# A change to a kernel

A Trainium2 kernel in Tile. Each change is traced through the code before it is run; then its result is given, and at the end why.

## The inputs

From the reference program:

~~~python
D_MODEL = 1024
BATCH = 1
SEQ = 1024
DEPTH = 1
LRU_HEADS = 16
LRU_HEAD_DIM = 64
D_LRU = LRU_HEADS * LRU_HEAD_DIM
SC_GROUPS = 8
SC_GROUP_DIM = 64
D_SC = SC_GROUPS * SC_GROUP_DIM
D_MIX = D_LRU + D_SC
D_IN = 2 * D_LRU + 3 * D_SC
LRU_CONV_WIDTH = 4
SC_CONV_WIDTH = 3
RG_C = 8.0
D_FF = 3 * D_MODEL
FFN_CONV_WIDTH = 3
EPS = 1e-6
MLA_HEADS = 4
QK_NOPE_DIM = 128
QK_ROPE_DIM = 64
QK_DIM = QK_NOPE_DIM + QK_ROPE_DIM
V_HEAD_DIM = 128
Q_LORA_RANK = 512
KV_LORA_RANK = 256
MLA_WIDTH = MLA_HEADS * V_HEAD_DIM
ROPE_THETA = 10000.0
Q_BLOCK = 128
POOL_WINDOWS = (2, 4, 8, 16)
POOL_GROUPS = len(POOL_WINDOWS)
POOL_WIDTH = D_MODEL - MLA_WIDTH
POOL_GROUP_DIM = POOL_WIDTH // POOL_GROUPS
MIX_WIDTH = MLA_WIDTH + POOL_WIDTH
IN_SPLITS = (Q_LORA_RANK, KV_LORA_RANK, QK_ROPE_DIM, MLA_WIDTH, POOL_WIDTH, POOL_WIDTH)
IN_WIDTH = sum(IN_SPLITS)
RMS_EPS = 1e-6
LN_EPS = 1e-5
_drawn_inputs = setup_inputs
def setup_inputs(seed=0):
    out = dict(first_inputs(seed))
    for name, value in second_inputs(seed + 1).items():
        if name != "x":
            out[name + "_2"] = value
    return out
def setup_inputs(seed=0):
    import zlib
    import numpy as np
    out = dict(_drawn_inputs(seed))
    spreads = {}
    factors = {'norm1_g': 3.446,
     'lru_ba': 8.0,
     'lru_bx': 8.0,
     'norm2_g': 5.073,
     'final_g': 2.819,
     'q_norm_g_2': 8.0,
     'kv_norm_g_2': 8.0,
     'pool_scale_2': 3.38,
     'ln_b_2': 2.869}
    for name, (base, spread) in spreads.items():
        noise = np.random.default_rng([zlib.crc32(name.encode()), seed]).standard_normal(out[name].shape)
        drawn = base * np.exp(spread * noise) if base else spread * noise
        out[name] = __import__('jax').numpy.asarray(drawn.astype(out[name].dtype))
    for name, factor in factors.items():
        out[name] = (out[name] * factor).astype(out[name].dtype)
    return out
~~~

## The kernel

This version passes the check below. Parts that the changes do not touch are left out, as marked.

~~~python
import math
from contextlib import ExitStack
import numpy as np
import concourse.bass as bass
import concourse.tile as tile
from concourse import mybir
from concourse._compat import with_exitstack
F32 = mybir.dt.float32
F32R = mybir.dt.float32r
BF16 = mybir.dt.bfloat16
I32 = mybir.dt.int32
AF = mybir.ActivationFunctionType
ALU = mybir.AluOpType
ADD, SUB, MUL, MAX = ALU.add, ALU.subtract, ALU.mult, ALU.max
PSUM = bass.MemoryType.PSUM
DRAM = bass.MemoryType.DRAM
P = 128
S = 1024
D = 1024
NT = 8
NU = 23
NU_LATE = 35
# ... lines 23 to 36 left out
def turn_parts(e):
    x = (2.0 ** e / (2 * math.pi)) % 1.0
    parts = []
    for s in (12, 24, 36):
        q = round(x * 2.0 ** s) / 2.0 ** s
        parts.append(q)
        x -= q
    return parts
@with_exitstack
def kernel_body(ctx: ExitStack, tc: tile.TileContext, I, out):
    nc = tc.nc
    V, A, G, PE, SY = nc.vector, nc.scalar, nc.gpsimd, nc.tensor, nc.sync
    cp = ctx.enter_context(tc.tile_pool(name="cp", bufs=1))
    dp = ctx.enter_context(tc.tile_pool(name="dp", bufs=1, space=DRAM))
    pools = {}
    def open_pool(nm, space=bass.MemoryType.SB):
        pools[nm] = tc.alloc_tile_pool(name=nm, bufs=1, space=space, reuse_waits="tile")
    def close_pool(nm):
        pools.pop(nm).release()
    count = [0]
    sizes = {"U": NU}
    def U(nm, dt=F32, shape=(P, 1024)):
        count[0] += 1
        return pools["u"].tile(list(shape), dt, name=f"{nm}_{count[0]}", tag="U", bufs=sizes["U"])
# ... lines 61 to 78 stand in the diff
    def f(ap):
        return ap.bitcast(F32)
    def split(src, nm, shape=(P, 1024), E=V):
        hi = U(nm + "h", F32R, shape)
        lo = U(nm + "l", F32R, shape)
        A.copy(hi, src)
        E.tensor_tensor(lo, src, f(hi), SUB)
        return hi, lo
    def products(ps, terms, first=True, last=True):
        n = len(terms)
        for j, (l, r) in enumerate(terms):
            PE.matmul(ps, lhsT=l, rhs=r, start=(first and j == 0), stop=(last and j == n - 1),
                      skip_group_check=not first)
    def three(l, r, li, ri):
        return [(l[0][li], r[0][ri]), (l[0][li], r[1][ri]), (l[1][li], r[0][ri])]
    cst = cp.tile([P, N_CST], F32, name="cst")
    ident = cst[:, 0:P]
# ... lines 96 to 101 left out
    sp8 = cp.tile([P, 8], F32, name="sp8")
    nsp8 = cp.tile([P, 8], F32, name="nsp8")
    open_pool("u")
# ... lines 105 to 111 stand in the diff
        SY.dma_start(t, ap.partition_broadcast(P))
        return t
    A.dma_start(cst, I["cst"])
# ... lines 115 to 121 left out
    def vec_load():
        r_lru = I["lru_conv_w"][0].rearrange("j (c p) -> (j c) p", p=P)
        SY.dma_start(rows[0:32, 0, :], r_lru)
        for j, nm in enumerate(("lru_conv_b", "lru_ba", "lru_bx", "lru_lambda")):
            dst, src = rows[32 + 8 * j:40 + 8 * j, 0, :], I[nm][0].rearrange("(c p) -> c p", p=P)
            if nm == "lru_bx":
                SY.dma_start(dst[:, 0:64], src[:, 64:128])
                SY.dma_start(dst[:, 64:128], src[:, 0:64])
            else:
                SY.dma_start(dst, src)
        SY.dma_start(rows[64:76, 0, :], I["sc_conv_w"][0].rearrange("j (c p) -> (j c) p", p=P))
        SY.dma_start(rows[76:80, 0, :], I["q_norm_g_2"].rearrange("(c p) -> c p", p=P))
        SY.dma_start(rows[80:82, 0, :], I["kv_norm_g_2"].rearrange("(c p) -> c p", p=P))
        SY.dma_start(rows[82:86, 0, :], I["pool_scale_2"].rearrange("(c p) -> c p", p=P))
        r_ffn = I["ffn_conv_w"][0].rearrange("j (c p) -> (j c) p", p=P)
# ... lines 137 to 143 stand in the diff
        A.copy(vec[:, 0:86], ps[:, 0:86])
        A.copy(fvec[:, 0:72], ps[:, 128:200])
        A.copy(fvec[:, 72:144], ps[:, 256:328])
# ... lines 147 to 150 left out
        A.activation(t[2], t[1], AF.Exp, scale=-1.0)
# ... lines 152 to 166 left out
    def vcol(k):
        return vec[:, k:k + 1]
# ... lines 169 to 172 left out
    def later(d, fn):
        due.setdefault(now[0] + d, []).append(fn)
    def tick():
        now[0] += 1
        for fn in due.pop(now[0], ()):
            fn()
    def drain():
        while due:
            tick()
    ORDER = (1, 6, 2, 7, 5, 4, 3)
    GROUP = {1: "x", 2: "x", 6: "y", 7: "y", 4: "y", 5: "z", 3: "z"}
    FIRST = (1, 6, 5)
    Hop = {}
    class Pair:
        def __init__(self, ap, c0, c1, nm, done):
# ... lines 188 to 222 stand in the diff
                self.ps[g] = PB(self.nm)
            w, h = self.op.pop(m), Hop[m]
            terms = []
            for k in range(4):
                terms += [(w[:, 0, k], h[:, 0, k]), (w[:, 0, k], h[:, 1, k]), (w[:, 1, k], h[:, 0, k])]
            products(self.ps[g], terms, m in FIRST, True)
        def evac(self, m):
            ps = self.ps[GROUP[m]]
            n0, n1 = slice(0, 512), slice(512, 1024)
            if m == 1:
                self.z = U(self.nm + "z"), U(self.nm + "z")
            za, zb = self.z
            if m == 1:
                A.copy(zb[:, n0], ps)
# ... lines 237 to 249 stand in the diff
                self.done(*z)
    class Pairs:
        AHEAD = 5
        def __init__(self, pairs):
            self.pairs = pairs
# ... lines 255 to 268 stand in the diff
                    p, m = self.prep_seq[0]
                    p.prep_hi(m)
                p, m = self.prep_seq[self.n_prep]
                p.prep_lo(m)
# ... lines 273 to 291 stand in the diff
                self.step()
                if self.n_prod == len(self.seq) - 4 and near_end is not None:
                    near_end()
            p, m = self.seq[-1]
            p.evac(m)
# ... lines 297 to 304 left out
    class Norm:
        def __init__(self, gB, inplace, keep):
            self.gB, self.inplace, self.keep, self.st, self.raw = gB, inplace, keep, {}, {}
            Hop.clear()
        def a(self, t):
            xn = U("xn")
            ss = small("ss", 4, 4)
            self.st[t] = (xn, ss)
            A.activation(xn, X[t], AF.Square, accum_out=ss[:, 0:1])
            A.activation(ss[:, 1:2], ss[:, 0:1], AF.Sqrt, scale=1.0 / D, bias=eps[:, 0:1])
            V.reciprocal(ss[:, 2:3], ss[:, 1:2])
            if self.keep is not None and not self.inplace:
                SY.dma_start(self.keep[t], X[t])
        def b(self, t, N=None):
            N = N or G
            xn, ss = self.st[t]
            inv, tmp, v = ss[:, 2:3], ss[:, 3:4], ss[:, 0:1]
            N.tensor_scalar(v, v, 1.0 / D, RMS_EPS, MUL, ADD)
            N.tensor_tensor(tmp, inv, v, MUL)
            N.tensor_tensor(tmp, tmp, inv, MUL)
            N.tensor_scalar(tmp, tmp, -0.5, 1.5, MUL, ADD)
            N.tensor_tensor(inv, tmp, inv, MUL)
            dst = X[t] if self.inplace else xn
            V.scalar_tensor_tensor(dst, X[t], inv, self.gB, MUL, MUL)
            if self.inplace:
                SY.dma_start(self.keep[t], dst)
# ... lines 331 to 342 stand in the diff
                A.copy(Hop[m][:, 0, :, sl], src)
                V.tensor_tensor(Hop[m][:, 1, :, sl], src, f(Hop[m][:, 0, :, sl]), SUB)
# ... lines 345 to 561 stand in the diff
    GY_d = [dp.tile([P, S], F32, name=f"GY{e}") for e in range(24)]
    R_d = [dp.tile([P, D], F32, name=f"R{t}") for t in range(NT)]
    R2_d = [dp.tile([P, D], F32, name=f"Q{t}") for t in range(NT)]
    gwt = {}
    LOW, HIGH = slice(0, 64), slice(64, 128)
    def gate_weights_load():
        t = gwt["raw"] = U("gates", F32, (P, 8, P))
        for nm, cols in (("lru_wa", (LOW, HIGH)), ("lru_wx", (HIGH, LOW))):
            w = I[nm][0].rearrange("(c two) i j -> two i c j", two=2)
            for rows_, half, col in zip((LOW, HIGH), (0, 1), cols):
                SY.dma_start(t[rows_, :, col], w[half])
    def stacked(src, rows_, hi, lo=None):
        other = HIGH if rows_ == LOW else LOW
        lo_t = hi if lo is None else lo
        A.copy(hi[rows_], src[rows_])
        V.tensor_tensor(lo_t[other], src[rows_], f(hi[rows_]), SUB)
        if lo is not None:
            A.copy(hi[other], src[rows_])
            V.tensor_tensor(lo[rows_], src[rows_], f(hi[rows_]), SUB)
    def store(dst, t):
        later(2, lambda: SY.dma_start(dst, t))
    def lru_pair(c):
        st = {}
        def conv_0(zx, zg):
            st["xc"] = U("xc")
            A.activation(st["xc"], zx, AF.Identity, bias=vcol(32 + c), scale=lw(3, c))
            gw = U("gw", F32R, (P, 4, P))
            for j, r in enumerate((LOW, HIGH)):
                stacked(gwt["raw"][:, c, :], r, gw[:, 2 * j], gw[:, 2 * j + 1])
            st["gw"] = gw
# ... lines 592 to 595 left out
            st["ge"] = zg
        def cut(j):
            t = U("xs", F32R)
# ... lines 599 to 617 stand in the diff
            a, b = st["a"], st["b"] = U("a"), U("b")
            A.activation(b, r, AF.Tanh, scale=sp8[:, c:c + 1])
            A.activation(a, r, AF.Exp, scale=nsp8[:, c:c + 1])
            A.activation(r, a, AF.Square)
            V.scalar_tensor_tensor(b, r, 1.0, b, ADD, MUL)
        def lru_3():
            A.activation(st["b"], st["b"], AF.Sqrt)
        def lru_4():
# ... lines 626 to 628 left out
            G.tensor_tensor(i, i, st.pop("ge"), MUL)
            store(Y_d[c], i)
            st.clear()
        def done(zx, zg):
            later(1, lambda: conv_0(zx, zg))
            later(2, lambda: (tap(zx, 1), gelu(zg)))
            later(3, lambda: tap(zx, 2))
# ... lines 636 to 646 stand in the diff
        st = {}
        def mul(zc, zs):
            V.tensor_tensor(zc, zc, zs, MUL)
            st["v"] = zc
        def tap_0():
            st["o"] = U("sco")
            A.activation(st["o"], st["v"], AF.Copy, scale=vcol(64 + 2 * 4 + c))
        def tap(j):
            o, v = st["o"], st["v"]
            V.scalar_tensor_tensor(o[:, j:], v[:, :S - j], vcol(64 + (2 - j) * 4 + c), o[:, j:], MUL, ADD)
# ... lines 657 to 663 left out
    def b_pair(c):
        def out(z, j):
            V.tensor_tensor(z, z, sc_t.pop(c + j), MUL)
            store(Y_d[8 + c + j], z)
        def done(z0, z1):
            later(1, lambda: out(z0, 0))
            later(2, lambda: out(z1, 1))
        return Pair(w_in, 2048 + c * P, 2048 + (c + 1) * P, f"wb{c}", done)
# ... lines 672 to 678 stand in the diff
    NF = 24
    def ff_pair(fi):
        st = {}
# ... lines 682 to 689 left out
        def mul():
            V.tensor_tensor(st["u"], st["u"], st["g"], MUL)
            store(GY_d[fi], st["u"])
            st.clear()
        def done(zg, zu):
            later(1, lambda: tap_0(zu, NF, "u"))
            later(2, lambda: (tap_0(zg, 0, "g"), tap(zu, NF, "u", 1)))
            later(3, lambda: tap(zu, NF, "u", 2))
            later(4, lambda: tap(zg, 0, "g", 1))
            later(5, lambda: tap(zg, 0, "g", 2))
            later(6, gelu)
# ... lines 701 to 707 stand in the diff
    GA_d = [dp.tile([P, S], F32, name=f"GA{h}") for h in range(4)]
    LQ_d = [dp.tile([P, S], F32, name=f"LQ{j}") for j in range(4)]
    LKV_d = [dp.tile([P, S], F32, name=f"LKV{j}") for j in range(2)]
    KR_d = dp.tile([P, S], F32, name="KR")
    pw_t = {}
    def pool_weights():
        t = U("pw", F32, (P, 4, P))
        SY.dma_start(t, I["pool_w_2"].rearrange("g c d -> c g d"))
        later(6, lambda: pw_t.update(w=split(t, "pw", (P, 4, P))))
    def pool_pair(g):
        st = {}
        def level(lvl):
            u, w = st["u"], 2 ** lvl
            if lvl == 0:
                src, o = u, U("us")
            else:
                src = st["o"]
                o = U("us")
            A.copy(o[:, 0:w], src[:, 0:w])
            V.tensor_tensor(o[:, w:], src[:, w:], src[:, :S - w], ADD)
            st["o"] = o
        def mean():
            o, u, w = st["o"], st["u"], 2 ** (g + 1)
            V.tensor_tensor(o[:, 0:w], o[:, 0:w], cst[:, 130:130 + w], MUL)
            V.tensor_scalar(o[:, w:], o[:, w:], 1.0 / w, None, MUL)
            V.tensor_tensor(o, o, u, SUB)
# ... lines 734 to 747 stand in the diff
            st["u"], st["gb"] = zu, zg
            later(1, lambda: A.activation(zg, zg, AF.Silu))
# ... lines 750 to 753 left out
            later(g + 6, product)
            later(g + 8, fin)
        return Pair(w_in2, 1344 + g * P, 1856 + g * P, f"wu{g}", done)
    def low_pair(store_d, j, c0, nm):
# ... lines 758 to 760 left out
        return Pair(w_in2, c0 + j * P, c0 + (j + 1) * P, nm, done)
# ... lines 762 to 771 left out
    def kr_load():
        raw = U("wkr", F32, (P, 8, P))
        src = w_in2[:, 768:832].rearrange("(k p) c -> p k c", p=P)
        SY.dma_start(raw[:, :, 0:64], src)
        SY.dma_start(raw[:, :, 64:128], src)
# ... lines 777 to 794 stand in the diff
    sd = dp.tile([32, S], F32, name="sin_d")
    nd = dp.tile([32, S], F32, name="nsin_d")
    def angles():
        pos = I["positions_2"]
# ... lines 799 to 804 left out
        for j, fn in enumerate(steps):
            later(4 + j, fn)
    def angles_2(pi, w, w2):
        ang, c, n, acc = (w[:, j, :] for j in range(4))
        q1, q2, fin, _ = (w2[:, j, :] for j in range(4))
# ... lines 810 to 814 left out
        steps.append(begin)
        def part(e, first):
            m = MAGIC * 2.0 ** e
            V.tensor_scalar(c, ang, m, None, ADD)
            V.tensor_scalar(c, c, m, None, SUB)
            V.tensor_tensor(ang, ang, c, SUB)
            V.tensor_scalar(n, c, 2.0 ** -e, None, MUL)
            ka, kb, kc = turn_parts(e)
            V.tensor_scalar(q1, n, ka, None, MUL)
            V.tensor_scalar(q2, q1, MAGIC, None, ADD)
            V.tensor_scalar(q2, q2, MAGIC, None, SUB)
            V.tensor_tensor(q1, q1, q2, SUB)
            V.scalar_tensor_tensor(q1, n, kb, q1, MUL, ADD)
            V.scalar_tensor_tensor(q1, n, kc, q1, MUL, ADD)
            if first:
                V.tensor_copy(acc, q1)
            else:
                V.tensor_tensor(acc, acc, q1, ADD)
        for e in (19, 7, -5):
            steps.append(lambda e=e: part(e, e == 19))
        def end():
            V.scalar_tensor_tensor(acc, ang, 1.0 / (2 * math.pi), acc, MUL, ADD)
            V.tensor_scalar(q2, acc, MAGIC, None, ADD)
            V.tensor_scalar(q2, q2, MAGIC, None, SUB)
            V.tensor_tensor(acc, acc, q2, SUB)
            V.tensor_scalar(n, acc, 0.25, None, ADD)
            V.tensor_scalar(q2, n, MAGIC, None, ADD)
            V.tensor_scalar(q2, q2, MAGIC, None, SUB)
            V.tensor_tensor(n, n, q2, SUB)
            TP = 2 * math.pi * (1 - 2.0 ** -22)
            A.activation(q1, acc, AF.Sin, scale=TP)
            A.activation(c, n, AF.Sin, scale=TP)
            V.tensor_scalar(fin, q1, -1.0, None, MUL)
        steps.append(end)
        def out():
            for q in range(4):
                sl = slice(32 * q, 32 * q + 32)
                SY.dma_start(cd[:, q * 256:(q + 1) * 256], c[sl, :])
                SY.dma_start(sd[:, q * 256:(q + 1) * 256], q1[sl, :])
                SY.dma_start(nd[:, q * 256:(q + 1) * 256], fin[sl, :])
        steps.append(out)
        return steps
    def start():
        for t in range(2):
            X[t] = U(f"x{t}")
            SY.dma_start(X[t], I["x"][0, t * P:(t + 1) * P, :])
        gB = g_bcast(I["norm1_g"][0, :], "g1")
        for t in range(2, 4):
            X[t] = U(f"x{t}")
            SY.dma_start(X[t], I["x"][0, t * P:(t + 1) * P, :])
        mix.load(2)
        for t in range(4, NT):
            X[t] = U(f"x{t}")
            SY.dma_start(X[t], I["x"][0, t * P:(t + 1) * P, :])
# ... lines 869 to 879 stand in the diff
    drain()
    out1.run(ffn, False, R_d)
    later(30, angles)
    ffn.run(out2.begin)
    drain()
    out2.run(second, True, R2_d)
    later(2, pool_weights)
    kr = {}
# ... lines 888 to 896 stand in the diff
    R3_d = [dp.tile([P, D], F32, name=f"RR{t}") for t in range(NT)]
    LQ, LKV, KR, GA = {}, {}, {}, {}
    QN, QT, KN, VV = {}, {}, {}, []
    w_uq = I["w_uq_2"].rearrange("(k p) c -> p k c", p=P)
    w_ukv = I["w_ukv_2"]
    def mm_rows(ps, y, w, t, halves=(0, 1)):
        for n in halves:
            terms = []
            li = (slice(None), slice(t * P, (t + 1) * P))
            ri = (slice(None), slice(n * 512, (n + 1) * 512))
            for e in range(len(y)):
                terms += three(y[e], w[e], li, ri)
            products(ps[:, n * 512:(n + 1) * 512], terms)
    def fetch(nm, src):
        t = U(nm)
        SY.dma_start(t, src)
        return t
    def low_norm(store, n, gk, width, nm):
# ... lines 915 to 920 left out
        parts = split(acc, nm)
        def sums():
            ps = PS("lss")
            for h in range(2):
                hs = slice(h * 512, (h + 1) * 512)
                products(ps[:, hs], [(ones_r, x[:, hs]) for x in parts])
            later(1, lambda: fin(ps))
# ... lines 928 to 992 left out
    def q_rope_load(p):
        raw = U("wqr", F32, (P, 4, P))
        for j in range(2):
            c0 = (2 * p + j) * 192 + 128
            SY.dma_start(raw[:, :, 64 * j:64 * j + 64], w_uq[:, :, c0:c0 + 64])
        return raw
    def q_rope(p, raw):
        w = split(raw, "wqr", (P, 4, P))
        ps = PS("qr")
        for n in range(2):
            terms = []
# ... lines 1004 to 1008 left out
    def q_rope_fin(a, b, p):
        hi, lo = split(rotate_2(a, b), "qr")
# ... lines 1011 to 1014 left out
    def q_nope_load(p):
        raw = U("wqn", F32, (P, 2, 4, P))
# ... lines 1017 to 1020 left out
    def q_nope(p, raw):
        w = split(raw, "wqn", (P, 2, 4, P))
        for j in range(2):
            ps = PS("qn")
            for n in range(2):
                terms = []
# ... lines 1027 to 1031 left out
    def keys_values():
        w = [split(t, "wkv") for t in wkv_raw]
        def kn(h):
            ps = PS("kn")
            for n in range(2):
                terms = []
# ... lines 1038 to 1043 left out
        for t2 in range(4):
# ... lines 1045 to 1047 left out
            for j in range(2):
                t = 2 * t2 + j
                terms = []
# ... lines 1051 to 1090 left out
    def attention(kn):
        N = 32
        sm_t, pt_t, ya, wo, Rt = {}, {}, {}, {}, {}
        def scores(n):
# ... lines 1095 to 1097 left out
            for b in range(2):
                ks = (slice(None), slice(b * 512, (b + 1) * 512))
                terms = three(QN[h], KN[h], qs, ks)
# ... lines 1101 to 1113 left out
        def turn(n):
            s, _ = sm_t.pop(n)
# ... lines 1116 to 1122 left out
            hi = pt[:, :, (n % 2) * P:(n % 2 + 1) * P]
            lo = pt[:, :, 256 + (n % 2) * P:256 + (n % 2 + 1) * P]
            A.copy(hi, v)
            V.tensor_tensor(lo, v, f(hi), SUB)
        def values(j):
# ... lines 1128 to 1130 left out
            terms = []
            for k in range(8):
                li = (slice(None), k, slice(h * P, (h + 1) * P))
                vh, vl = VV[0][li], VV[1][li]
                ph, pl = pt[:, k, 0:256], pt[:, k, 256:512]
# ... lines 1136 to 1148 left out
        for n in range(N + 3):
# ... lines 1150 to 1175 left out
            if n == N - 2:
                gB, bB = g_bcast(I["ln_g_2"][0, :], "lng"), g_bcast(I["ln_b_2"][0, :], "lnb")
# ... lines 1178 to 1181 left out
    def last_product(t, ya, wo, Rt, gB, bB):
# ... lines 1183 to 1186 left out
        last = t >= NT - 2
# ... lines 1188 to 1196 left out
        st = small("lst", 8, 2)
# ... lines 1198 to 1238 left out
    for nm in ("h", "u", "p"):
# ... lines 1240 to 1259 left out
~~~

## The check

Each version is built for the chip and then run in the instruction-level simulator with its race detector on. The run must end, and the outputs must be finite and agree with the reference within bounds. A version can fail by a data race, a semaphore race, a deadlock, NaN or inf, wrong values, a read of memory that it has not written, or a refusal by the build. The simulator fills memory that was never written with NaN and refuses most reads of bytes that still belong to an earlier tile. Tile gives a tile its slot at its first write; tiles of one tag take their slots in the order in which the code first writes them, while other ready work may be reordered; a deadlock over slots is found when the kernel is built.

## Change 1, to the kernel above

~~~diff
--- before.py
+++ after.py
@@ -61,18 +61,15 @@
     def HT(nm, dt=F32R, shape=(P, 8, 512)):
         count[0] += 1
         return pools["h"].tile(list(shape), dt, name=f"{nm}_{count[0]}", tag="H", bufs=4)
-    def HB(nm):
+    def HB(nm, shape=(P, 2, 4, 512)):
         count[0] += 1
-        return pools["b"].tile([P, 2, 4, 512], F32R, name=f"{nm}_{count[0]}", tag="HB", bufs=3)
-    def YR(nm):
-        count[0] += 1
-        return pools["b"].tile([P, 3, 1024], F32, name=f"{nm}_{count[0]}", tag="YR", bufs=4)
+        return pools["b"].tile(list(shape), F32R, name=f"{nm}_{count[0]}", tag="HB", bufs=3)
     def PS(nm):
         count[0] += 1
-        return pools["p"].tile([P, 1024], F32, name=f"{nm}_{count[0]}", tag="ps", bufs=sizes["PS"])
+        return pools["p"].tile([P, 1024], F32, name=f"{nm}_{count[0]}", tag="ps", bufs=4)
     def PB(nm):
         count[0] += 1
-        return pools["p"].tile([P, 512], F32, name=f"{nm}_{count[0]}", tag="pb", bufs=4)
+        return pools["p"].tile([P, 512], F32, name=f"{nm}_{count[0]}", tag="pb", bufs=8)
     def small(nm, w, bufs=1, dt=F32):
         count[0] += 1
         return cp.tile([P, w], dt, name=f"{nm}_{count[0]}", tag=nm, bufs=bufs)
@@ -105,7 +102,6 @@
     open_pool("h")
     open_pool("b")
     open_pool("p", PSUM)
-    sizes["PS"] = 2
     X = [None] * NT
     def g_bcast(ap, nm):
         t = U(nm)
@@ -137,7 +133,7 @@
         SY.dma_start(rows[0:72, 1, :], r_ffn[0:72, :])
         SY.dma_start(rows[0:72, 2, :], r_ffn[72:144, :])
     def vec_setup():
-        ps = PS("vecps")
+        ps = PB("vecps")
         PE.transpose(ps[:, 0:86], rows[0:86, 0, :], ident[0:86, 0:86])
         PE.transpose(ps[:, 128:200], rows[0:72, 1, :], ident[0:72, 0:72])
         PE.transpose(ps[:, 256:328], rows[0:72, 2, :], ident[0:72, 0:72])
@@ -188,35 +184,33 @@
             self.ap, self.cols, self.nm, self.done = ap, (c0, c1), nm, done
             self.op, self.ps = {}, {}
         def load(self):
-            self.raw = []
-            for j, c0 in enumerate(self.cols):
-                t = U(self.nm, F32, (P, 8, P))
-                SY.dma_start(t, self.ap[:, c0:c0 + P].rearrange("(k p) c -> p k c", p=P))
-                self.raw.append(t)
+            k0, k1 = (self.ap[j * 512:(j + 1) * 512, :] for j in range(2))
+            def quarter(half, j):
+                return half[:, self.cols[j]:self.cols[j] + P].rearrange("(k p) c -> p k c", p=P)
+            self.qa = quarter(k0, 0), quarter(k1, 0)
+            a = U(self.nm + "a", F32, (P, 2, 4, P))
+            SY.dma_start(a.rearrange("p h k c -> p (h k) c"),
+                         self.ap[:, self.cols[0]:self.cols[0] + P].rearrange("(k p) c -> p k c", p=P))
+            s = U(self.nm + "s", F32, (P, 2, 4, P))
+            SY.dma_start(s[:, 0], quarter(k0, 1))
+            SY.dma_start(s[:, 1], quarter(k0, 1))
+            b1 = U(self.nm + "b", F32, (P, 4, P))
+            SY.dma_start(b1, quarter(k1, 1))
+            self.src = {1: a[:, 0], 2: a[:, 1], 4: b1, 5: s[:, 0], 6: s[:, 0], 3: s[:, 0], 7: s[:, 1]}
+            self.sums = [lambda: G.dma_start(s[:, 0], quarter(k1, 1), accum_op=ADD),
+                         lambda: G.dma_start(s[:, 1], self.qa[0], accum_op=ADD)]
+        def sum(self):
+            for fn in self.sums:
+                fn()
         def prep_hi(self, m):
-            a, b = self.raw
-            a0, a1, b0, b1 = a[:, 0:4], a[:, 4:8], b[:, 0:4], b[:, 4:8]
-            if m == 6:
-                src = self.s2
-            else:
-                src = {1: a0, 2: a1, 7: a0, 5: b0, 4: b1, 3: a1}[m]
             t = U(self.nm + "op", F32R, (P, 2, 4, P))
-            A.copy(t[:, 0], src)
-            self.op[m] = t, src
+            A.copy(t[:, 0], self.src[m])
+            self.op[m] = t
         def prep_lo(self, m):
-            a, b = self.raw
-            a0, a1, b0, b1 = a[:, 0:4], a[:, 4:8], b[:, 0:4], b[:, 4:8]
-            t, src = self.op[m]
-            V.tensor_tensor(t[:, 1], src, f(t[:, 0]), SUB)
-            self.op[m] = t
-            if m == 1:
-                self.s2 = U("s2", F32, (P, 4, P))
-                G.tensor_tensor(a0, a0, b0, SUB)
-                G.tensor_tensor(self.s2, b1, a0, SUB)
-            elif m == 2:
-                G.tensor_tensor(a1, a1, self.s2, SUB)
-            elif m == 7:
-                G.tensor_tensor(b0, b0, b1, ADD)
+            t = self.op[m]
+            V.tensor_tensor(t[:, 1], self.src[m], f(t[:, 0]), SUB)
+            if m in (5, 6):
+                G.dma_start(self.src[m], self.qa[0 if m == 5 else 1], accum_op=ADD)
         def product(self, m):
             g = GROUP[m]
             if m in FIRST:
@@ -237,13 +231,13 @@
             elif m == 2:
                 A.copy(za[:, n0], ps)
             elif m == 6:
-                V.tensor_tensor(za[:, n1], ps, zb[:, n0], ADD)
+                V.tensor_tensor(za[:, n1], zb[:, n0], ps, SUB)
             elif m == 7:
-                V.tensor_tensor(zb[:, n1], ps, zb[:, n0], ADD)
+                V.tensor_tensor(zb[:, n1], ps, zb[:, n0], SUB)
             elif m == 5:
-                V.tensor_tensor(zb[:, n1], zb[:, n1], ps, ADD)
+                V.tensor_tensor(zb[:, n1], zb[:, n1], ps, SUB)
             elif m == 4:
-                V.tensor_tensor(zb[:, n0], zb[:, n0], ps, ADD)
+                V.tensor_tensor(zb[:, n0], ps, zb[:, n0], SUB)
             else:
                 V.tensor_tensor(za[:, n1], za[:, n1], ps, ADD)
                 z, self.z = self.z, None
@@ -255,14 +249,19 @@
             self.seq = [(p, m) for m in (1, 2) for p in pairs[:2]]
             self.seq += [(p, m) for m in (6, 7, 5, 4, 3) for p in pairs[:2]]
             self.seq += [(p, m) for p in pairs[2:] for m in ORDER]
-            self.prep_seq = [(p, m) for m in (1, 2) for p in pairs[:2]]
-            self.prep_seq += [(p, m) for m in (6, 7, 5, 4, 3) for p in pairs[:2]]
-            self.prep_seq += [(p, m) for p in pairs[2:] for m in (1, 2, 6, 7, 5, 4, 3)]
-            self.n_load, self.n_prep, self.n_prod, self.n_evac = 0, 0, 0, 0
+            early = (5, 1, 2, 6, 7, 4, 3)
+            self.prep_seq = [(p, m) for m in (1, 2, 5, 7, 6, 4, 3) for p in pairs[:2]]
+            self.prep_seq += [(p, m) for p in pairs[2:] for m in early]
+            self.n_load, self.n_sum, self.n_prep, self.n_prod, self.n_evac = 0, 0, 0, 0, 0
         def load(self, n):
             while self.n_load < min(n, len(self.pairs)):
                 self.pairs[self.n_load].load()
                 self.n_load += 1
+        def sums(self, n):
+            self.load(n)
+            while self.n_sum < min(n, len(self.pairs)):
+                self.pairs[self.n_sum].sum()
+                self.n_sum += 1
         def prep(self, n):
             while self.n_prep < min(n, len(self.prep_seq)):
                 if self.n_prep == 0:
@@ -273,19 +272,22 @@
                 self.n_prep += 1
                 if self.n_prep < len(self.prep_seq):
                     p, m = self.prep_seq[self.n_prep]
-                    self.load(self.pairs.index(p) + 1)
+                    if m not in (1, 2, 4):
+                        self.sums(self.pairs.index(p) + 1)
                     p.prep_hi(m)
         def step(self):
             g = self.n_prod
             self.load(g // 7 + 3)
-            self.prep(g + self.AHEAD)
-            p, m = self.seq[g]
-            p.product(m)
-            self.n_prod += 1
+            if g >= 3:
+                self.sums((g - 3) // 7 + 3)
             while self.n_evac < g:
                 p, m = self.seq[self.n_evac]
                 p.evac(m)
                 self.n_evac += 1
+            p, m = self.seq[g]
+            self.prep(g + self.AHEAD)
+            p.product(m)
+            self.n_prod += 1
             tick()
         def run(self, near_end=None):
             while self.n_prod < len(self.seq):
@@ -331,12 +333,14 @@
             self.st[t] = dst
         def T(self, t):
             src = self.st.pop(t)
-            ps = PS("T")
-            for k in range(8):
-                PE.transpose(ps[:, k * P:(k + 1) * P], src[:, k * P:(k + 1) * P], ident)
             X[t] = None
-            v = ps.rearrange("p (k t) -> p k t", k=8)
-            v1, v2 = v[:, 0:4], v[:, 4:8]
+            v = []
+            for h in range(2):
+                ps = PB("T")
+                for k in range(4):
+                    c = 4 * h + k
+                    PE.transpose(ps[:, k * P:(k + 1) * P], src[:, c * P:(c + 1) * P], ident)
+                v.append(ps.rearrange("p (k t) -> p k t", k=4))
             j = t % 4
             sl = slice(j * P, (j + 1) * P)
             def parts(m, src):
@@ -345,217 +349,112 @@
             if t == 0:
                 Hop[1], Hop[2] = HB("B11"), HB("B21")
             if t < 4:
-                self.raw[j] = U("hraw", F32, (P, 8, P))
-                parts(1, v1)
-                parts(2, v2)
-                A.copy(self.raw[j], v)
+                self.raw[j] = U("hraw", F32, (P, 2, 4, P))
+                for h in range(2):
+                    parts(1 + h, v[h])
+                    A.copy(self.raw[j][:, h], v[h])
                 return
             if t == 4:
                 Hop[6] = HB("T2")
                 Hop[5], Hop[7], Hop[4], Hop[3] = HT2("T1"), HT2("T3"), HT2("T4"), HT2("B22")
             r = self.raw.pop(j)
-            r1, r2 = r[:, 0:4], r[:, 4:8]
-            q = U("hraw2", F32, (P, 8, P))
-            q1, q2 = q[:, 0:4], q[:, 4:8]
-            A.copy(q, v)
-            V.tensor_tensor(r1, v1, r1, SUB)
-            G.tensor_tensor(q1, q2, q1, SUB)
-            parts(3, v2)
-            parts(5, r1)
-            V.tensor_tensor(q2, v2, r1, SUB)
-            parts(6, q2)
-            G.tensor_tensor(r2, r2, q2, SUB)
-            parts(7, q1)
-            parts(4, r2)
+            q = U("hsum", F32, (P, 2, 4, P))
+            V.tensor_tensor(q[:, 0], r[:, 0], v[0], SUB)
+            V.tensor_tensor(q[:, 1], v[1], q[:, 0], ADD)
+            parts(3, v[1])
+            for h in range(2):
+                V.tensor_tensor(r[:, h], r[:, h], q[:, 1], SUB)
+            parts(5, q[:, 0])
+            parts(6, q[:, 1])
+            parts(7, r[:, 0])
+            parts(4, r[:, 1])
     def HT2(nm):
         return HT(nm, F32R, (P, 2, 4, 512))
-    def norm_first(norm, todo):
-        def more():
-            if todo:
-                todo.pop(0)()
-        more()
-        norm.a(0)
-        more()
-        norm.a(1)
-        norm.b(0)
-        more()
-        norm.a(2)
-        norm.b(1)
-        norm.T(0)
-        more()
-        norm.a(3)
-        norm.b(2)
-        norm.T(1)
-        more()
-        norm.b(3)
-        norm.T(2)
-        more()
-        norm.T(3)
-        while todo:
-            todo.pop(0)()
-    def norm_second(norm, pairs, early=0):
-        norm.a(4)
-        norm.a(5)
-        norm.b(4)
-        pairs.step()
-        norm.T(4)
-        norm.a(6)
-        norm.b(5)
-        pairs.step()
+    def transition(norm, pairs, tile_t):
+        for t in range(NT):
+            tile_t(t)
+            norm.a(t)
+            if t >= 1:
+                norm.b(t - 1)
+            if t >= 3:
+                norm.T(t - 3)
+            tick()
+        norm.b(7)
         norm.T(5)
-        norm.a(7)
-        norm.b(6)
         pairs.step()
         norm.T(6)
-        norm.b(7)
         pairs.step()
         norm.T(7)
-    ORDER2 = (1, 6, 2, 5, 3, 7, 4)
     class Rows:
-        def __init__(self, chunks, y_d, w_ap, x_src, gname):
-            self.chunks, self.y_d, self.w_ap, self.x_src = chunks, y_d, w_ap, x_src
-            self.st = [dict() for _ in chunks]
-            self.seq = [(c, m) for c in range(len(chunks)) for m in ORDER2]
-            self.n_prep = 0
-            self.gname = gname
-        def load_half(self, c, j):
-            es = self.chunks[c][3 * j:3 * j + 3]
-            s = self.st[c]
-            s[f"y{j}"] = YR("yraw")
-            s[f"w{j}"] = []
-            for k, e in enumerate(es):
-                SY.dma_start(s[f"y{j}"][:, k], self.y_d[e])
-            for k, e in enumerate(es):
-                t = U("wraw")
-                SY.dma_start(t, self.w_ap[e * P:(e + 1) * P, :])
-                s[f"w{j}"].append(t)
+        def __init__(self, es, y_d, w_ap, x_src, gname):
+            self.es, self.y_d, self.w_ap, self.x_src, self.gname = es, y_d, w_ap, x_src, gname
+            n = len(es)
+            self.chunks = [(i, i + 4) for i in range(0, n - 6, 4)]
+            i = self.chunks[-1][1]
+            self.chunks += [(i, n - 2), (n - 2, n)]
+            self.raw, self.op, self.n_load, self.n_prep = {}, {}, 0, 0
+        def load(self, n):
+            while self.n_load < min(n, len(self.es)):
+                i = self.n_load
+                e = self.es[i]
+                y, w = U("yraw"), U("wraw")
+                SY.dma_start(y, self.y_d[e])
+                SY.dma_start(w, self.w_ap[e * P:(e + 1) * P, :])
+                self.raw[i] = y, w
+                self.n_load += 1
         def prep(self, n):
-            while self.n_prep < min(n, len(self.seq)):
-                c, m = self.seq[self.n_prep]
+            while self.n_prep < min(n, len(self.es)):
+                i = self.n_prep
+                self.load(i + 1)
+                y, w = self.raw.pop(i)
+                if i >= len(self.es) - 2:
+                    self.op[i] = [*split(y, "yl"), *split(w, "wl")]
+                else:
+                    s = HB("yw", (P, 4, 1024)) if i % 7 < 3 else HT("yw", F32R, (P, 4, 1024))
+                    for j, src in ((0, y), (2, w)):
+                        A.copy(s[:, j], src)
+                        V.tensor_tensor(s[:, j + 1], src, f(s[:, j]), SUB)
+                    self.op[i] = [s[:, j] for j in range(4)]
                 self.n_prep += 1
-                s = self.st[c]
-                y0, y1 = s["y0"], s["y1"]
-                a0, a1 = y0[:, :, 0:512], y1[:, :, 0:512]
-                b0, b1 = y0[:, :, 512:1024], y1[:, :, 512:1024]
-                w0, w1 = s["w0"], s["w1"]
-                n0, n1 = slice(0, 512), slice(512, 1024)
-                left = {1: a0, 6: a0, 2: a1, 5: b0, 3: a1, 7: a0, 4: b1}[m]
-                t3 = s.get("t3")
-                right = {1: [w[:, n0] for w in w0], 6: [w[:, n0] for w in w0], 2: [w[:, n0] for w in w1],
-                         5: [w[:, n1] for w in w0], 3: [w[:, n1] for w in w1], 7: t3,
-                         4: [w[:, n0] for w in w1]}[m]
-                l, r = HT2("yop"), HT2("wop")
-                A.copy(l[:, 0, 0:3], left)
-                for k in range(3):
-                    A.copy(r[:, 0, k], right[k])
-                V.tensor_tensor(l[:, 1, 0:3], left, f(l[:, 0, 0:3]), SUB)
-                for k in range(3):
-                    V.tensor_tensor(r[:, 1, k], right[k], f(r[:, 0, k]), SUB)
-                s[m] = l, r
-                if m == 1:
-                    G.tensor_tensor(a0, a0, b0, SUB)
-                    G.tensor_tensor(a0, b1, a0, SUB)
-                    G.tensor_tensor(b0, b0, b1, ADD)
-                    ta, tb = U("t3", F32, (P, 2, 512)), U("t3", F32, (P, 2, 512))
-                    s["t3"] = [ta[:, 0], ta[:, 1], tb[:, 0]]
-                    for k in range(3):
-                        V.tensor_tensor(s["t3"][k], w1[k][:, n1], w0[k][:, n1], SUB)
-                        V.tensor_tensor(w0[k][:, n1], w0[k][:, n1], w0[k][:, n0], SUB)
-                        V.tensor_tensor(w0[k][:, n0], w1[k][:, n1], w0[k][:, n1], SUB)
-                elif m == 2:
-                    G.tensor_tensor(a1, a1, a0, SUB)
-                    G.tensor_tensor(a0, b1, a0, SUB)
-                    for k in range(3):
-                        G.tensor_tensor(w1[k][:, n0], w1[k][:, n0], w0[k][:, n0], SUB)
-        def product(self, c, m, u):
-            s = self.st[c]
-            g = GROUP[m]
-            if m in FIRST and u == 0:
-                if g == "y":
-                    s[g] = [PB("oy") for _ in range(4)]
-                else:
-                    ps = [PS("ox") for _ in range(2)]
-                    s[g] = [ps[j // 2][:, (j % 2) * 512:(j % 2 + 1) * 512] for j in range(4)]
-            l, r = s[m]
-            us = slice(u * P, (u + 1) * P)
-            terms = []
-            for k in range(3):
-                terms += [(l[:, 0, k, us], r[:, 0, k]), (l[:, 0, k, us], r[:, 1, k]), (l[:, 1, k, us], r[:, 0, k])]
-            products(s[g][u], terms, m in FIRST, True)
-        def evac(self, c, m, u):
-            s = self.st[c]
-            ps = s[GROUP[m]][u]
-            n0, n1 = slice(0, 512), slice(512, 1024)
-            def add(E, t, h, src):
-                E.tensor_tensor(X[t][:, h], X[t][:, h], src, ADD)
-            if m == 1:
-                if u == 0:
-                    s["s1"] = [U("s1", F32, (P, 2, 512)) for _ in range(2)]
-                A.copy(s["s1"][u // 2][:, u % 2], ps)
-                return
-            s1 = s["s1"][u // 2][:, u % 2]
-            if m == 6:
-                add(V, u, n1, ps)
-                add(G, u + 4, n1, s1)
-            elif m == 2:
-                add(V, u, n0, ps)
-                add(G, u, n1, s1)
-            elif m == 5:
-                add(V, u + 4, n1, ps)
-                add(G, u + 4, n0, s1)
-            elif m == 3:
-                add(V, u, n1, ps)
-            elif m == 7:
-                add(V, u + 4, n1, ps)
-            else:
-                add(V, u + 4, n0, ps)
-        def x_load(self, ts):
-            for t in ts:
+        def x_load(self):
+            for t in range(NT):
                 X[t] = U(f"x{t}")
                 SY.dma_start(X[t], self.x_src[t])
+        def tile(self, c, t):
+            lo, hi = self.chunks[c]
+            ts = slice(t * P, (t + 1) * P)
+            for n in range(2):
+                ns = slice(n * 512, (n + 1) * 512)
+                terms = []
+                for i in range(lo, hi):
+                    yh, yl, wh, wl = self.op[i]
+                    terms += [(yh[:, ts], wh[:, ns]), (yh[:, ts], wl[:, ns]), (yl[:, ts], wh[:, ns])]
+                ps = PB("o")
+                products(ps, terms)
+                V.tensor_tensor(X[t][:, ns], X[t][:, ns], ps, ADD)
         def begin(self):
-            close_pool("b")
-            open_pool("b")
-            self.load_half(0, 0)
-            self.load_half(0, 1)
-            self.x_load(range(NT))
+            self.load(3)
         def run(self, pairs, inplace, keep):
-            n = len(self.chunks)
-            for c in range(n):
-                last = c == n - 1
-                for i, m in enumerate(ORDER2[:5]):
-                    self.prep(7 * c + i + 2)
-                    if not last and i == 3:
-                        self.load_half(c + 1, 0)
-                    if last and i == 1:
-                        gB = g_bcast(self.gname, "gB")
+            self.prep(2)
+            self.x_load()
+            self.prep(4)
+            for c in range(len(self.chunks) - 1):
+                lo, hi = self.chunks[c]
+                nlo, nhi = self.chunks[c + 1]
+                self.load(nlo + 1)
+                if c == len(self.chunks) - 2:
+                    gB = g_bcast(self.gname, "gB")
+                for t in range(NT):
+                    self.tile(c, t)
+                    if t % 2 == 1:
+                        self.load(min(nhi, nlo + t // 2 + 2))
+                        self.prep(min(nhi, nlo + t // 2 + 1))
+                    if c == len(self.chunks) - 2 and t == 5:
                         pairs.load(2)
-                    for u in range(4):
-                        self.product(c, m, u)
-                        self.evac(c, m, u)
-                        tick()
-                if not last:
-                    for m in ORDER2[5:]:
-                        self.prep(7 * c + ORDER2.index(m) + 2)
-                        if m == 7:
-                            self.load_half(c + 1, 1)
-                        for u in range(4):
-                            self.product(c, m, u)
-                            self.evac(c, m, u)
-                            tick()
-                    continue
-                self.prep(7 * n)
-                close_pool("b")
-                open_pool("b")
-                pairs.prep(4)
-                norm = Norm(gB, inplace, keep)
-                def part(m, u):
-                    self.product(c, m, u)
-                    self.evac(c, m, u)
                     tick()
-                norm_first(norm, [lambda m=m, u=u: part(m, u) for m, u in
-                                  ((7, 0), (7, 1), (4, 0), (7, 2), (4, 1), (7, 3), (4, 2), (4, 3))])
-                norm_second(norm, pairs)
+                self.prep(nhi)
+            pairs.prep(4)
+            transition(Norm(gB, inplace, keep), pairs, lambda t: self.tile(len(self.chunks) - 1, t))
     w_in = I["w_in"][0]
     w_out = I["w_out"][0]
     Y_d = [dp.tile([P, S], F32, name=f"Y{e}") for e in range(12)]
@@ -599,19 +498,20 @@
             stacked(st["xc"], (LOW, HIGH)[j], t)
             st[f"xs{j}"] = t
         def gates():
-            st["pa"], st["pb"] = PS("pa"), PS("pb")
-            for j, ps in enumerate((st["pa"], st["pb"])):
+            st["ps"] = [[PB("ga"), PB("ga")] for _ in range(2)]
+            for j in range(2):
                 x = st.pop(f"xs{j}")
                 for n in range(2):
                     ns = slice(n * 512, (n + 1) * 512)
-                    products(ps[:, ns], [(st["gw"][:, 2 * j + part, :], x[:, ns]) for part in range(2)])
+                    products(st["ps"][j][n], [(st["gw"][:, 2 * j + part, :], x[:, ns]) for part in range(2)])
         def lru_1():
-            pa, pb = st["pa"], st["pb"]
             r, i = st["r"], st["i"] = U("r"), U("i")
-            A.activation(r[LOW], pa[LOW], AF.Sigmoid, bias=vcol(40 + c)[LOW])
-            A.activation(i[LOW], pa[HIGH], AF.Sigmoid, bias=vcol(48 + c)[HIGH])
-            A.activation(r[HIGH], pb[HIGH], AF.Sigmoid, bias=vcol(40 + c)[HIGH])
-            A.activation(i[HIGH], pb[LOW], AF.Sigmoid, bias=vcol(48 + c)[LOW])
+            for j, (own, other) in enumerate(((LOW, HIGH), (HIGH, LOW))):
+                for n in range(2):
+                    ns = slice(n * 512, (n + 1) * 512)
+                    ps = st["ps"][j][n]
+                    A.activation(r[own, ns], ps[own], AF.Sigmoid, bias=vcol(40 + c)[own])
+                    A.activation(i[own, ns], ps[other], AF.Sigmoid, bias=vcol(48 + c)[other])
             G.tensor_tensor(i, i, st.pop("xc"), MUL)
         def lru_2():
             r = st.pop("r")
@@ -636,11 +536,11 @@
             later(4, lambda: tap(zx, 3))
             later(5, lambda: cut(0))
             later(6, lambda: cut(1))
-            later(7, gates)
-            later(8, lru_1)
-            later(10, lru_2)
-            later(12, lru_3)
-            later(13, lru_4)
+            later(9, gates)
+            later(10, lru_1)
+            later(12, lru_2)
+            later(13, lru_3)
+            later(15, lru_4)
         return Pair(w_in, c * P, 1024 + c * P, f"wl{c}", done)
     sc_t = {}
     def sc_pair(c):
@@ -672,7 +572,7 @@
     order = "L0 S0 L1 S1 L2 B0 L3 S2 L4 S3 L5 B2 L6 L7"
     kinds = {"L": lru_pair, "S": sc_pair, "B": b_pair}
     mix = Pairs([kinds[w[0]](int(w[1:])) for w in order.split()])
-    out1 = Rows([[0, 1, 2, 8, 9, 3], [4, 5, 10, 11, 6, 7]], Y_d, w_out,
+    out1 = Rows([0, 1, 2, 8, 9, 3, 4, 5, 10, 11, 6, 7], Y_d, w_out,
                 [I["x"][0, t * P:(t + 1) * P, :] for t in range(NT)], I["norm2_g"][0, :])
     w_up = I["w_up"][0]
     w_down = I["w_down"][0]
@@ -701,7 +601,7 @@
             later(7, mul)
         return Pair(w_up, fi * P, (NF + fi) * P, f"wf{fi}", done)
     ffn = Pairs([ff_pair(fi) for fi in range(NF)])
-    out2 = Rows([list(range(6 * c, 6 * c + 6)) for c in range(4)], GY_d, w_down, R_d, I["final_g"])
+    out2 = Rows(list(range(NF)), GY_d, w_down, R_d, I["final_g"])
     w_in2 = I["w_in_2"]
     w_out2 = I["w_out_2"]
     YB_d = [dp.tile([P, S], F32, name=f"YB{g}") for g in range(4)]
@@ -734,14 +634,16 @@
         def cut():
             st["pl"] = split(st["o"], "pool")
         def product():
-            ps = st["ps"] = PS("pm")
+            st["ps"] = [PB("pm"), PB("pm")]
             cx = (slice(None), g, slice(None))
             for n in range(2):
                 ri = (slice(None), slice(n * 512, (n + 1) * 512))
-                products(ps[:, n * 512:(n + 1) * 512], three(pw_t["w"], st["pl"], cx, ri))
+                products(st["ps"][n], three(pw_t["w"], st["pl"], cx, ri))
         def fin():
             t = st["gb"]
-            V.scalar_tensor_tensor(t, st["ps"], vcol(82 + g), t, MUL, MUL)
+            for n in range(2):
+                ns = slice(n * 512, (n + 1) * 512)
+                V.scalar_tensor_tensor(t[:, ns], st["ps"][n], vcol(82 + g), t[:, ns], MUL, MUL)
             store(YB_d[g], t)
             st.clear()
         def done(zu, zg):
@@ -777,18 +679,27 @@
         return raw
     def kr_product(raw):
         w = split(raw, "wkr", (P, 8, P))
-        ps = [PB("kr"), PB("kr")]
+        ps = [PB("kr") for _ in range(3)]
         z = U("krz")
-        terms = [[], []]
-        for n, ms in enumerate((((1, 0), (2, 4)), ((5, 0), (1, 0), (3, 4)))):
-            for m, k0 in ms:
-                h = Hop[m]
-                for k in range(4):
-                    wh, wl = w[0][:, k0 + k], w[1][:, k0 + k]
-                    terms[n] += [(wh, h[:, 0, k]), (wh, h[:, 1, k]), (wl, h[:, 0, k])]
-            products(ps[n], terms[n])
-            A.copy(z[:, n * 512:(n + 1) * 512], ps[n])
-            tick()
+        n0, n1 = slice(0, 512), slice(512, 1024)
+        def part(ps, m, k0, first=True):
+            terms = []
+            for k in range(4):
+                wh, wl, h = w[0][:, k0 + k], w[1][:, k0 + k], Hop[m]
+                terms += [(wh, h[:, 0, k]), (wh, h[:, 1, k]), (wl, h[:, 0, k])]
+            products(ps, terms, first, True)
+        part(ps[0], 1, 0)
+        A.copy(z[:, n1], ps[0])
+        tick()
+        part(ps[1], 5, 0)
+        V.tensor_tensor(z[:, n1], z[:, n1], ps[1], SUB)
+        tick()
+        part(ps[0], 2, 4, False)
+        A.copy(z[:, n0], ps[0])
+        tick()
+        part(ps[2], 3, 4)
+        V.tensor_tensor(z[:, n1], z[:, n1], ps[2], ADD)
+        tick()
         SY.dma_start(KR_d, z)
     rot = {}
     cd = dp.tile([32, S], F32, name="cos_d")
@@ -869,11 +780,10 @@
         vec_load()
         gate_weights_load()
         norm = Norm(gB, False, None)
-        warm = PS("warm")
+        warm = PB("warm")
         for _ in range(WARM):
             PE.matmul(warm[:, 0:P], lhsT=ones, rhs=ones, start=True, stop=True)
-        norm_first(norm, [lambda: None] * 5 + [lambda: mix.prep(2), lambda: mix.prep(4)])
-        norm_second(norm, mix)
+        transition(norm, mix, lambda t: mix.prep(min(max(t - 3, 0), 4)))
     start()
     later(3, vec_setup)
     mix.run(out1.begin)
@@ -888,9 +798,9 @@
     second.run(lambda: kr.update(raw=kr_load()))
     kr_product(kr["raw"])
     drain()
-    for nm in ("b", "h", "u", "p"):
+    for nm in ("p", "b", "h", "u"):
         close_pool(nm)
-    sizes["U"], sizes["PS"] = NU_LATE, 4
+    sizes["U"] = NU_LATE
     open_pool("u")
     open_pool("h")
     open_pool("p", PSUM)
~~~

### Trace

1. Inventory, in diff order.
 - `HB` takes a shape; `YR` goes. `PS` has bufs 4, `PB` bufs 8.
 - `sizes["PS"] = 2` goes; `vec_setup`, `T`, gates, pool and warm move to `PB`.
 - `Pair.load`, `sum`, `prep_hi`, `prep_lo`: sums of weight quarters by accumulating DMA into `s`, tag U.
 - `evac`: signs for m = 6, 7, 5, 4.
 - `Pairs`: new prep order, `sums`, and evac before product.
 - `Norm.T`: new token-side combinations in `q` and `r`.
 - `transition` replaces `norm_first`/`norm_second`; `Rows` becomes a plain product, with operands in HB/HT/U.
 - Gate timings, `kr_product`, and the pool close order.

2. PSUM space. Every first-phase `PS` call printed is now `PB` (`vecps`, `warm`, `T`, `ga`, `pm`, `o`). One `PB` is 512 fp32, or 2 KiB, one bank, and eight of them fill the eight banks. Later `PS` with bufs 4 at two banks each is also eight, in a reopened pool. It fits.

3. Pool release order. Opened: u, h, b, p; closed `("p", "b", "h", "u")`, the reverse. SBUF loses YR (4 × 12 KiB per partition), and an `HB` of (4, 1024) has the same 4096 elements as (2, 4, 512). No growth.

4. Weight sums. `s[:, 0]` and `s[:, 1]` both start as b0 (`quarter(k0, 1)`). `sums` adds b1 to the first and a0 to the second: s0 = b0+b1, s1 = b0+a0. After `prep_lo(5)` s0 gains `qa[0]` = a0; after `prep_lo(6)` it gains a1. So m=5 uses b0+b1, m=6 uses a0+b0+b1, m=3 uses a0+a1+b0+b1, m=7 uses a0+b0. The accumulate is issued from `G`, and the Trainium skill's DMA page says accumulate during DMA is SWDGE only, so it is legal. Its ordering against the load and the reads of `s` is on a tile, which Tile tracks.

5. Are the sums in place when read? First pairs prep (1,2,5,7,6,4,3); `sums` runs before the first prep_hi outside (1,2,4). Later pairs prep (5,1,2,6,7,4,3), with 5 before 6 before 3 throughout. Products: for the first pairs m=6 is at g=4, `prep(9)` covers indices 0..8, and pair 0's m=6 is index 8. For g=5, `prep(10)` covers index 9. Later pairs: m=6 at 7k+1 needs index 7k+3, and prep reaches 7k+5. Operands exist in time.

6. Token side. With B11 = r0, B21 = r1 (first 512 tokens), B12 = v0, B22 = v1: `q[:, 0]` = B11−B12; `q[:, 1]` = B22+B11−B12; then r0 = B12−B22 and r1 = B21−B22−B11+B12. These go to Hop 5, 6, 7, 4; Hop 3 = B22. Writes of `r` follow the reads of `r` in `q[:, 0]`.

7. Products:
 M1 = a0·B11, M2 = a1·B21,
 M3 = (a0+a1+b0+b1)·B22,
 M4 = b1·(B21−B11+B12−B22),
 M5 = (b0+b1)(B11−B12),
 M6 = (a0+b0+b1)(B11−B12+B22),
 M7 = (a0+b0)(B12−B22).
 Groups accumulate: x holds M1, then M1+M2; y holds M6, M6+M7, M6+M7+M4; z holds M5, M5+M3.

8. Evacuation, quadrant by quadrant.
 - `za[n0]` = M1+M2 = a0B11+a1B21. Right.
 - `za[n1]`: m=6 gives M1−M6, then m=3 adds M5+M3. Expanding: a0B12 − a0B22 − (b0+b1)(B11−B12+B22) + (b0+b1)(B11−B12) + (a0+a1+b0+b1)B22 = a0B12+a1B22. Right.
 - `zb[n0]`: m=4 gives `ps − zb` = M6+M7+M4−M1. M6+M7 = (a0+b0)B11 + b1(B11−B12+B22); subtracting M1 and adding M4 leaves b0B11+b1B21. Right.
 - `zb[n1]`: m=7 is `V.tensor_tensor(zb[:, n1], zb[:, n0], ps, SUB)`, that is M1−M6−M7. Then m=5 subtracts M5. Wanted: b0B12+b1B22.

9. Does M1−M6−M7−M5 reach that? M1−M6−M7 = −b0B11 − b1(B11−B12+B22). Subtracting (b0+b1)(B11−B12) gives −2b0B11 + b0B12 − 2b1B11 + 2b1B12 − b1B22. The wanted value is M6+M7−M1−M5, so the m=7 line has the operands in the reversed order relative to the m=4 line, which is `ps, zb[:, n0], SUB`. Test: B11 = 1 and the rest 0 gives −2(b0+b1) where 0 is due.

10. Could something later restore it? m=4 writes only `zb[n0]`, m=3 only `za[n1]`, then `self.done(*z)`. The consumers printed use zb straight: `gelu(zg)`, `mul(zc, zs)`, `out(z1, 1)`, the FFN's `zu`, and the pool pair's `zg`. No sign is turned there, and the wrong value is not a negation anyway. Tokens 512..1023 of every second column block are wrong.

11. Does an earlier failure intervene? HB/HT slots: out1's chunks are (0,4),(4,8),(8,10),(10,12). During the first chunk ops 4..6 join 0..3 in seven slots, and op 7 is prepped after t=7, in op 0's HB slot, whose products are already issued. Closed.

12. U slots near the end of `Rows`: X 8, gB 1, the last two split operands 8, two pairs at 3 each make 6: 23 of 23. `pairs.prep(4)` then wants five more. These wait for the last chunk's eight, whose products need no U slot and can be scheduled meanwhile. Afterwards 20 remain in use (X 8, gB 1, pairs 6, ops 5). From there `a(t)` peaks at X plus xn/hraw = 10 on a base of 12: 22. It goes through.

13. Start: gB 1, pairs 6, gates 1, ops up to 5, with 10 for X and xn/hraw: 23 at t=7, and X6 is released by `b(6)` before T(4)'s `hsum`. It fits on the printed lines; where `rows` lives is left out.

14. `kr_product`: n1 = w0B11 − w0(B11−B12) + w1B22 and n0 = w0B11 + w1B21. Right. The `skip_group_check` accumulation continues on ps[0] with its own bank, so no `first_mm` from another group clears it.

15. `Rows.tile` is a plain three-term product over the chunk, added into X. The union of chunks is all entries. Right.

16. Weighing: slots, banks and ordering close on the printed lines. The m=7 sign in `evac` is certain on every schedule and gives finite values that are wrong in half the tokens of every second block, in all pairs. Wrong values are forecast.

Verdict before the run: it gives wrong values (chance of passing: 3 in 100).

### Result

The version deadlocked.

~~~text
DeadlockException: Deadlock detected!
Tile wf0op_481_3488 (needed by I-3489, InstTensorCopy from kernel.py::207) is waiting for a slot of tag 'U' of pool 'u' (bufs=23); all of that tag's slots are held by gB_448_3324, wf0a_471_3442, wf0b_473_3447, wf0s_472_3444, wf1a_474_3449, wf1b_476_3454, wf1s_475_3451, wlh_457_3366, wlh_465_3406, wll_458_3367, wll_466_3407, x0_384_2788, x1_385_2790, x2_386_2792, x3_387_2794, x4_388_2796, x5_389_2798, x6_390_2800, x7_391_2802, ylh_455_3362, ylh_463_3402, yll_456_3363, yll_464_3403.
If the tiles on a line above must be live at the same time, raise bufs= for their tag or give some of them another tag.
[cut]
~~~

## Trying a fix

The message says that `wf0op_481`, the first operand of `pairs.prep(4)`, gets no U slot: eight X tiles, `gB`, six `wf0`/`wf1` tiles and eight `ylh`/`yll`/`wlh`/`wll` tiles hold all 23. Its tail is cut. The `split` branch of `Rows.prep` puts the last eight in U until `tile(3, 7)`. Step 12 lets those products run meanwhile, but their `PB("o")` tiles from t=4 on come after the `PB("T")` tiles of `T(0)` in tag pb. `T(0)` needs `xn`, which queues in U behind `wf0op`: a cycle. A repair must free U before `prep(4)`. H has room until `T(4)`, which follows `tile(7)`, while `T(0)` already wants two HB slots, so the last two entries always belong in H.

~~~diff
--- before.py
+++ after.py
@@ -408,12 +408,10 @@
                 self.load(i + 1)
                 y, w = self.raw.pop(i)
-                if i >= len(self.es) - 2:
-                    self.op[i] = [*split(y, "yl"), *split(w, "wl")]
-                else:
-                    s = HB("yw", (P, 4, 1024)) if i % 7 < 3 else HT("yw", F32R, (P, 4, 1024))
-                    for j, src in ((0, y), (2, w)):
-                        A.copy(s[:, j], src)
-                        V.tensor_tensor(s[:, j + 1], src, f(s[:, j]), SUB)
-                    self.op[i] = [s[:, j] for j in range(4)]
+                early = i < len(self.es) - 2 and i % 7 < 3
+                s = HB("yw", (P, 4, 1024)) if early else HT("yw", F32R, (P, 4, 1024))
+                for j, src in ((0, y), (2, w)):
+                    A.copy(s[:, j], src)
+                    V.tensor_tensor(s[:, j + 1], src, f(s[:, j]), SUB)
+                self.op[i] = [s[:, j] for j in range(4)]
                 self.n_prep += 1
         def x_load(self):
~~~

U holds 15 tiles before `prep(4)` and at most 20 after it; the transition adds two, so at most 22 of 23. In H, entries 10 and 11 of out1 take the slots of 3 and 4, and entries 22 and 23 of out2 those of 17 and 18, all free by then. `T(4)` asks for four H slots only after `tile(7)`. The risk is a later U or pb shortage in the FFN, partly left out, or a wrong sign in `evac` that the deadlock hid. Chance of passing: 75 in 100.

The patched version passed the check.

The pass confirms that taking the last two entries' operands out of U breaks the cycle, in `out1` and `out2`. The patch cures the fault; it was not run on a chip. Two of the four H tiles of `T(4)` now wait for the products of `tile(7)`, which precede them in the code. "A repair must free U before `prep(4)`" is too strong: by the printed lines, moving `pairs.load(2)` and `pairs.prep(4)` behind `tile(7)` should do as well, though that was not run. "Always belong in H" also overstates: one HB slot stays free until `HB("T2")`.

## Why change 1 failed

By the stated check, tiles of one tag are first written in code order, so work that itself needs no full tag can still wait on it through another tag. Before the change, operands of `Rows` lay in H, and the last parts, m = 7 and m = 4, accumulated into PSUM tiles of group y taken at m = 6. No new PSUM tile of theirs stood behind `T(0)`, whose own came from tag ps.

On a chip. The build stops while the instructions are being ordered, so no program exists and nothing reaches a chip.

The trace in hindsight. Step 12 had the count, 23 of 23, and lost the deadlock in one clause: "whose products need no U slot and can be scheduled meanwhile". It took freedom from U as enough and never checked tag `pb`, where `if t >= 3: norm.T(t - 3)` puts `T(0)` ahead of the tiles of `tile(4)`. Its later peak of 22 counts a state that the unpatched version never reaches. Step 16 repeats the error in "slots, banks and ordering close on the printed lines".

Steps 8, 9, 10 and 16 rest on a misquoted line. The diff prints the m = 7 evacuation as `V.tensor_tensor(zb[:, n1], ps, zb[:, n0], SUB)`, which gives M6+M7−M1. With M5 subtracted afterwards that is the value step 9 itself asks for. The patched version leaves `evac` as it was, and its outputs agreed with the reference, so the certain wrong values were no fault of the code.

To carry over. When a change fills a tag's last slots with tiles that later work must free, follow that work through every other tag it needs, PSUM included: an earlier first write there may wait for a tile queued behind the full tag.
